# A change to a kernel

A Trainium2 kernel in raw Bass. Each change is traced through the code before it is run; then its result is given, and at the end why.

## The inputs

From the reference program:

~~~python
D_MODEL = 1024
BATCH = 1
SEQ = 256
DEPTH = 2
GRID_W = 64
CTX_LEN = 256
N_MIXERS = 3
D_FF = 4 * D_MODEL
DEEPNORM_ALPHA = (2 * DEPTH) ** 0.25
DEEPNORM_BETA = (8 * DEPTH) ** -0.25
LN_EPS = 1e-5
RMS_EPS = 1e-6
GLA_HEADS = 4
GLA_DK = D_MODEL // 2
GLA_DV = D_MODEL
GLA_HK = GLA_DK // GLA_HEADS
GLA_HV = GLA_DV // GLA_HEADS
GLA_RANK = 16
GLA_GATE_NORM = 16.0
GLA_CHUNK = 64
GLA_IN = 2 * GLA_DK + 2 * GLA_DV + 2 * GLA_RANK
SSD_DI = 2 * D_MODEL
SSD_HEADDIM = 64
SSD_HEADS = SSD_DI // SSD_HEADDIM
SSD_GROUPS = 8
SSD_REP = SSD_HEADS // SSD_GROUPS
SSD_STATE = 128
SSD_CONV = 5
SSD_CHUNK = 64
SSD_GN = SSD_GROUPS * SSD_STATE
SSD_CONV_DIM = SSD_DI + 2 * SSD_GN
SSD_IN = SSD_DI + SSD_CONV_DIM + 2 * SSD_HEADS
HY_ORDER = 2
HY_SHORT = 3
HY_EMB = 33
HY_FW = 64
HY_DECAY_TARGET = 1e-2
HY_FAST_DECAY = 0.3
HY_SLOW_DECAY = 1.5
HY_FILTER_GAIN = 0.05
HEAD_DIM = 64
ROPE_BASE = 10000.0
EPS = 1e-6
NEG_INF = -1e30
Q_BLOCK = 128
NA_HEADS = 8
NA_WIN_R = 8
NA_WIN_C = 16
def setup_inputs(seed=0):
    out = dict(first_inputs(seed))
    for name, value in second_inputs(seed + 1).items():
        if name != "x":
            out[name + "_2"] = value
    return out
def setup_inputs(seed=0):
    import zlib
    import numpy as np
    out = dict(_drawn_inputs(seed))
    spreads = {}
    factors = {'gla_b_a2': 5.122,
     'gla_norm': 8.0,
     'ssd_conv_b': 8.0,
     'ssd_d': 8.0,
     'ssd_norm': 8.0,
     'na_rpb_2': 8.0,
     'na_q_g_2': 8.0,
     'na_k_g_2': 8.0,
     'mla_cq_g_2': 8.0,
     'mla_ckv_g_2': 6.794,
     'mla_q_g_2': 8.0,
     'mla_k_g_2': 8.0,
     'diff_q_g_2': 8.0,
     'diff_k_g_2': 8.0,
     'diff_lk1_2': 5.045,
     'diff_lq2_2': 8.0,
     'diff_lk2_2': 3.063,
     'diff_subln_g_2': 3.768}
    for name, (base, spread) in spreads.items():
        noise = np.random.default_rng([zlib.crc32(name.encode()), seed]).standard_normal(out[name].shape)
        drawn = base * np.exp(spread * noise) if base else spread * noise
        out[name] = __import__('jax').numpy.asarray(drawn.astype(out[name].dtype))
    for name, factor in factors.items():
        out[name] = (out[name] * factor).astype(out[name].dtype)
    return out
~~~

## The kernel

This version passes the check below. Parts that the changes do not touch are left out, as marked.

~~~python
import math
from contextlib import ExitStack, contextmanager, nullcontext
import concourse.bass as bass
from concourse import mybir
from concourse.alu_op_type import AluOpType as ALU
F32 = mybir.dt.float32
F32R = mybir.dt.float32r
U8 = mybir.dt.uint8
ACT = mybir.ActivationFunctionType
AX_X = mybir.AxisListType.X
P = 128
D = 1024
KD = D // P
NCTX = 256
NLAT = 256
T = NCTX + NLAT
# ... lines 17 to 25 left out
GH, GDK, GDV = 4, 128, 256
# ... lines 27 to 44 left out
FIRST = 3
# ... lines 46 to 58 left out
class Build:
# ... lines 60 to 71 left out
        self.tiles = []
# ... lines 73 to 75 left out
        self.phases = {}
# ... lines 77 to 81 left out
    def sem(self, name):
        name = SHARED.get(name, name)
        if name not in self.sems:
            self.sems[name] = self.ctx.enter_context(self.nc.semaphore(name))
            self.total[name] = self.base[name] = 0
        return self.sems[name]
    def tick(self, name, by=1):
        sem = self.sem(name)
        self.total[SHARED.get(name, name)] += by * self.times
        return sem
    def nth(self, name, n):
        self.sem(name)
        return self.base[SHARED.get(name, name)] + n
# ... lines 95 to 130 left out
        self.phases[phase] = (first, len(sources), t0, len(self.tiles) - t0)
# ... lines 132 to 137 left out
        self.phases[phase] = (len(self.slots), 0, g, 1)
# ... lines 139 to 163 left out
    def round_weights(self, act, upto):
        upto = min(upto, len(self.slots) - 1)
        for n in range(self.next_split["act"], upto + 1):
            if self.slots[n][3]:
                if self.round_nth[n] > RING:
                    name, count = self.split_release[self.round_nth[n] - 1 - RING]
                    act.wait_ge(self.sem(name), count)
                act.wait_ge(*self.weights_in(n))
                act.activation(self.part(self.whi_r, n), self.slot(n), ACT.Copy)\
                    .then_inc(self.tick("weights_rounded"), 1)
        self.next_split["act"] = max(self.next_split["act"], upto + 1)
# ... lines 175 to 184 left out
    def passes(self, n, cols, parts):
        hi, lo = self.part(self.whi_r, n), self.part(self.wlo_r, n)
# ... lines 187 to 191 left out
    def passes_by_token(self, n, parts):
        hi, lo = self.part(self.whi_r, n), self.part(self.wlo_r, n)
# ... lines 194 to 201 left out
        _, engine, nth = self.tiles[g]
# ... lines 203 to 220 left out
    def first_products(self, pe, n, g, cols, beside=None):
# ... lines 222 to 224 left out
        for k in range(KD):
# ... lines 226 to 228 left out
            for j, (a, e) in enumerate(cols):
                hi, lo = self.part(self.whi_r, n + j)[:, k, :], self.part(self.wlo_r, n + j)[:, k, :]
                xh, xl = self.input((a, e))(k)
                for i, (l, r) in enumerate(((hi, xh), (hi, xl), (lo, xh))):
# ... lines 233 to 236 left out
    def part_products(self, pe, n, g, cols, ks, start, stop):
        for k in ks:
            if not start:
                pe.wait_ge(self.sem("input_split"), self.nth("input_split", k + 1))
            for j in range(FIRST):
# ... lines 242 to 244 left out
                hi, lo = self.part(self.whi_r, n + j)[:, k, :], self.part(self.wlo_r, n + j)[:, k, :]
                xh, xl = self.input(cols)(k)
                for i, (l, r) in enumerate(((hi, xh), (hi, xl), (lo, xh))):
# ... lines 248 to 263 left out
    def first_products_by_token(self, pe, phase):
        s0, _, t0, _ = self.phases[phase]
        for s in range(VS):
            n = s0 + s
            hi, lo = self.part(self.whi_r, n), self.part(self.wlo_r, n)
            pe.wait_ge(*self.weights_split(n))
            for i in range(VK):
                k = s * VK + i
                pe.wait_ge(self.sem("input_split"), self.nth("input_split", k + 1))
                for j in range(TT):
                    xh, xl = self.tokens(k, j)
                    self.product(pe, t0 + j, lambda x: x, [(xh, hi[:, i, :]), (xl, hi[:, i, :]), (xh, lo[:, i, :])],
                                 first=k == 0, last=k == KD - 1, frees=i == VK - 1 and j == TT - 1)
    def tokens(self, k, j):
        return self.UH_r[:, k, j * P:(j + 1) * P], self.UL_r[:, k, j * P:(j + 1) * P]
    def sb(self, stack, name, shape, dt=F32):
        self.names[name] = self.names.get(name, -1) + 1
        if self.names[name]:
            name += f"_{self.names[name]}"
        return stack.enter_context(self.nc.sbuf_tensor(name, shape, dt))
def run_lengths(width, step):
    return [(a, min(a + step, width)) for a in range(0, width, step)]
def build(nc, d, out, dump=None, until=99):
    ctx = ExitStack()
    with ctx:
# ... lines 289 to 316 left out
        with ExitStack() as late:
            input_parts(b, late, False)
# ... lines 319 to 336 left out
def make_plan(b):
    d = b.dram
    def tiles(w, k):
# ... lines 340 to 346 left out
    def feature_major(phase, w, engine="act", low="pool", banks=BANKS):
        s = tiles(w, KD)
# ... lines 349 to 365 left out
    feature_major("gla_out", d["gla_w_out"][0], "dve", "dve")
# ... lines 367 to 381 left out
    def mix(l, r):
        a, u = g0 + r * D, d["w_br_2"][l, r]
        gate = tiles(d["w_in_2"][l][:, a:a + D], KD)
# ... lines 385 to 388 left out
    for l in range(DEPTH):
# ... lines 390 to 393 left out
        s = [x for a, e in ((1536, 1920), (1920, 2176), (2208 - P, 2208), (z0 + BW, z0 + 2 * BW)) for x in tiles(w[:, a:e], KD)]
# ... lines 395 to 423 left out
def ada_copy(b, act, phase, r, bank):
    g = b.phases[phase][2] + r
    before = ADA_ROUND[phase] + r
# ... lines 427 to 429 left out
    act.activation(b.ada_flat[:], b.psum[:, bank, :], ACT.Copy).then_inc(b.reads_out(g), 1)
# ... lines 431 to 458 left out
class VectorSums:
# ... lines 460 to 505 left out
    def copy_sums(self, act, g):
# ... lines 507 to 510 left out
        act.activation(b.ada_flat[:], b.psum[:, self.SUM, :], ACT.Copy).then_inc(b.tick("group_flat"), 1)
# ... lines 512 to 522 left out
    def copy_vector(self, act, g):
# ... lines 524 to 527 left out
        act.activation(b.ada_vec[:, 0:KD, :].rearrange("p (h t) v -> p h t v", h=2), self.turned(), ACT.Copy)\
            .then_inc(b.tick("group_copied"), 1)
    def finish(self, engine, g, copied):
# ... lines 531 to 540 left out
        at = where[1] + ((3 if blk else 6) * l + vec) * KD
        bias = b.cols[:, where[0], at:at + KD].rearrange("p (h t) -> p h t", h=2).unsqueeze(3).broadcast_to([P, 2, KD // 2, 2])
# ... lines 543 to 695 left out
def input_parts(b, st, raw=None):
    b.UH = b.sb(st, "input_hi", [P, KD, T])
    b.UL = b.sb(st, "input_lo", [P, KD, T])
    b.UH_r, b.UL_r = b.UH[:].bitcast(F32R), b.UL[:].bitcast(F32R)
    if raw is not False:
        b.raw = b.sb(st, "input_raw", [P, 2, T]) if raw is None else raw
# ... lines 702 to 713 left out
def round_input(b, act, k, seg):
    act.wait_ge(b.sem("modulated"), b.nth("modulated", k + 1))
    act.activation(b.UH_r[:, k, seg[0]:seg[1]], b.raw[:, k % 2, seg[0]:seg[1]], ACT.Copy)\
        .then_inc(b.tick("input_rounded"), 1)
def split_input(b, dve, k, seg):
    dve.wait_ge(b.sem("input_rounded"), b.nth("input_rounded", k + 1))
    dve.tensor_tensor(b.UL_r[:, k, seg[0]:seg[1]], b.raw[:, k % 2, seg[0]:seg[1]], b.UH[:, k, seg[0]:seg[1]],
# ... lines 721 to 737 left out
class LayerSums:
    SHIFT, SUM, SQUARES = 4, 5, 6
    RING = 4
    def __init__(self, b, st, l, gate, seg, g0, late, rate=None, sq=None, acc=None):
# ... lines 742 to 760 left out
    def tensor_last(self, pe):
# ... lines 762 to 772 left out
        add(self.SUM, self.tile(KD - 1), False).then_inc(b.tick("layer_summed"), 1)
        pe.wait_ge(b.sem("tile_squared"), b.nth("tile_squared", KD))
        add(self.SQUARES, self.sq[:, (KD - 1) % self.RING, :], False).then_inc(b.tick("layer_summed"), 1)
    def scalar(self, act, m):
        b = self.b
        if m == 0:
            act.wait_ge(b.sem("mean_spread"), b.nth("mean_spread", 1))
            act.activation(self.shift[:], b.psum[:, self.SHIFT, 0:self.n], ACT.Copy, scale=1.0 / P)\
# ... lines 781 to 823 left out
def layer_norm_stage(b, l, i, seg, dst, follow=None, room=None, bring=None):
# ... lines 825 to 829 left out
    w0 = (2 * l + i) * KD
    st = ExitStack()
    with st:
# ... lines 833 to 838 left out
        def wide(c):
            return b.cols[:, c[0], c[1] + w0:c[1] + w0 + KD].unsqueeze(2).broadcast_to([P, KD, 2])
        def tile(k):
            return b.H1[:, k, a:e]
        with b.stage() as block:
            @block.sync
            def _(sp):
# ... lines 846 to 849 left out
                else:
                    b.load(sp, q0 + FIRST - 1 + RAW)
# ... lines 852 to 875 left out
            def _(act):
# ... lines 877 to 884 left out
                for k in range(KD):
                    act.wait_ge(b.sem("scaled"), b.nth("scaled", k + 1))
# ... lines 887 to 893 left out
                    else:
                        act.activation(dst[:, k, a:e], tile(k), ACT.Identity, bias=column(b, C_LNB, w0 + k),
                                       scale=column(b, C_LNG, w0 + k)).then_inc(b.tick("layer_normed"), 1)
                        if k >= 2:
                            act.wait_ge(b.sem("square_added"), b.nth("square_added", k - 1))
                        act.activation(sq[:, k % 2, :], tile(k), ACT.Square, bias=column(b, C_LNB, w0 + k),
                                       scale=column(b, C_LNG, w0 + k)).then_inc(b.tick("norm_squared"), 1)
            @block.vector
            def _(dve):
                def centre(k):
                    dve.tensor_tensor(tile(k), tile(k), b.psum[:, MEAN, 0:n], ALU.subtract).then_inc(b.tick("centred"), 1)
                def scale(k):
                    dve.wait_ge(b.sem("centred"), b.nth("centred", k + 1))
                    dve.tensor_tensor(tile(k), tile(k), b.psum[:, RATE, 0:n], ALU.mult).then_inc(b.tick("scaled"), 1)
                mu, mm, var = (stat[:, j, 0:nt] for j in range(3))
                dve.wait_ge(b.sem("layer_summed"), b.nth("layer_summed", -1))
# ... lines 910 to 913 left out
                dve.wait_ge(b.sem("layer_summed"), b.nth("layer_summed", 0))
# ... lines 915 to 932 left out
                if follow:
                    split_input(b, dve, KD - 1, seg)
            @block.gpsimd
            def _(pool):
                if follow:
                    sh, sc = (0, KD) if follow[1] == 0 else (3 * KD, 4 * KD)
                    pool.wait_ge(b.sem("vectors_shifted"), b.all("vectors_shifted"))
                    pool.tensor_tensor(gains[:, 0], b.mod1[:, follow[0], sc:sc + KD, :], wide(C_LNG), ALU.mult)
                    pool.tensor_tensor(gains[:, 1], b.mod1[:, follow[0], sc:sc + KD, :], wide(C_LNB), ALU.mult)\
                        .then_inc(b.tick("gains_ready"), 1)
                    pool.wait_ge(b.sem("gains_ready"), b.nth("gains_ready", 1))
                    pool.tensor_tensor(gains[:, 1], gains[:, 1], b.mod1[:, follow[0], sh:sh + KD, :], ALU.add)\
                        .then_inc(b.tick("gains_ready"), 1)
                    b.split_weights(pool, "pool", follow[2] + RING - 1)
def finish_layer(b, l, seg, dst):
# ... lines 948 to 950 left out
    st = ExitStack()
    with st:
        second = l == 0
        if second:
            input_parts(b, st)
# ... lines 956 to 976 left out
        layer_norm_stage(b, l, 0, seg, b.H1, (l, 1, u0, t0, [seg] * FIRST), None, None if second else bring_tokens)
        with b.stage() as block:
# ... lines 979 to 1005 left out
            def _(pe):
# ... lines 1007 to 1014 left out
                for i in range(2):
                    for j in range(0 if i else FIRST, HT):
# ... lines 1017 to 1022 left out
                        if not second and i == 0 and FIRST <= j < FIRST + KD // 2:
                            turn_tokens(2 * (j - FIRST))
                            turn_tokens(2 * (j - FIRST) + 1)
# ... lines 1026 to 1046 left out
            def _(act):
                def round_hidden(i, j):
                    act.wait_ge(b.sem("squared"), b.nth("squared", i * HT + j + 1))
                    act.activation(hid_hi_r[:, j, :], hid[:, j % NH, :], ACT.Copy).then_inc(b.tick("hidden_rounded"), 1)
                def context(i, j):
                    if i == 0 and FIRST < j <= FIRST + KD // 2:
                        for k in range(2 * (j - FIRST - 1), 2 * (j - FIRST)):
                            act.wait_ge(b.sem("tile_turned"), b.nth("tile_turned", k + 1))
                            act.activation(b.H2[:, k, 0:NCTX], b.psum[:, 4 + k % 4, 0:NCTX], ACT.Copy)\
                                .then_inc(b.tick("tile_copied"), 1)
                    if i == 0 and FIRST < j <= FIRST + KD:
                        k = j - FIRST - 1
# ... lines 1059 to 1067 left out
                    if i and 1 <= j <= KD:
                        k = j - 1
                        act.wait_ge(b.sem("scaled"), b.nth("scaled", k + 1))
                        act.activation(b.UH_r[:, k, 0:NCTX], context_raw[:, k % 2, :], ACT.Identity, bias=b.mod2[:, 0, k, 1:2])\
                            .then_inc(b.tick("input_rounded"), 1)
# ... lines 1073 to 1104 left out
            def _(pool):
# ... lines 1106 to 1108 left out
                else:
                    b.split_weights(pool, "pool", n0 + FIRST - 1)
            @block.vector
            def _(dve):
# ... lines 1113 to 1116 left out
                def context(i, j):
                    if i == 0 and FIRST < j <= FIRST + KD:
                        k = j - FIRST - 1
# ... lines 1120 to 1130 left out
                    if i and 2 <= j <= KD + 1:
                        k = j - 2
                        dve.wait_ge(b.sem("input_rounded"), b.nth("input_rounded", k + 1))
                        dve.scalar_tensor_tensor(b.UL_r[:, k, 0:NCTX], context_raw[:, k % 2, :], b.mod2[:, 0, k, 1:2],
                                                 b.UH[:, k, 0:NCTX], ALU.add, ALU.subtract).then_inc(b.tick("input_split"), 1)
                    if i and j < KD:
                        if j >= 2:
                            dve.wait_ge(b.sem("input_split"), b.nth("input_split", j - 1))
                        dve.scalar_tensor_tensor(context_raw[:, j % 2, :], b.H2[:, j, 0:NCTX], b.mod2[:, 0, KD + j, 1:2],
                                                 context_rate[:], ALU.mult, ALU.mult).then_inc(b.tick("scaled"), 1)
# ... lines 1141 to 1159 left out
                            if second:
                                vectors.add(dve, HT + 2 * m)
                                vectors.add(dve, HT + 2 * m + 1)
                sums.vector(dve, (lambda m: m < 5 and [vectors.add(dve, 6 * KD + n) for n in range(2 * m - 2, 2 * m) if n >= 0])
                            if second else None)
    if dst is not None:
        layer_norm_stage(b, l, 1, seg, dst)
def gla_layer(b):
    st = ExitStack()
    with st:
        qk = b.sb(st, "gla_qk", [P, GH, 2, T])
        v = b.sb(st, "gla_v", [P, TT, D])
        gate = b.sb(st, "gla_gate", [P, KD, T])
        cum = b.sb(st, "gla_cum", [P, 2, GH, T])
        qT, kT = qk[:, :, 0, :], qk[:, :, 1, :]
        stat = b.sb(st, "gla_stat", [P, GH, TT])
        oT = qk[:].rearrange("p h a t -> p (h a) t")
        room = [x[:].rearrange(s) for x, s in ((qk, "p h a t -> p (h a t)"), (v, "p t n -> p (t n)"),
                                               (gate, "p k t -> p (k t)"), (cum, "p z h t -> p (z h t)"))]
        gla_project(b, qT, kT, v, gate, cum, room)
        gla_core(b, qk, v, cum, oT, stat)
        gla_out(b, oT, gate, stat)
def add_squares(b, pe, bank, sq):
    for vt in range(2):
        for t in range(TT):
            ins = pe.matmul(b.psum[:, bank, t:t + 1], sq[:, vt, t * P:(t + 1) * P], b.ones[:, 0:1],
                            start=vt == 0 and t == 0, stop=vt == 1 and t == TT - 1, skip_group_check=True)
    ins.then_inc(b.tick("square_added"), 1)
def gla_project(b, qT, kT, v, gate, cum, room):
    d = b.dram
    st = ExitStack()
    with st:
        input_parts(b, st)
        aT = b.sb(st, "gla_a", [2 * GRANK, T])
        wa = b.sb(st, "gla_wa", [2 * GRANK, 2, GH * GDK])
# ... lines 1195 to 1202 left out
        with b.stage() as block:
            a0, _, at, _ = b.phases["gla_a"]
            q0, _, qt, _ = b.phases["gla_qk"]
            v0, _, vt, _ = b.phases["gla_v0"]
# ... lines 1207 to 1229 left out
            def _(pe):
                front.tensor(pe)
                b.first_products_by_token(pe, "gla_v0")
                def logits(n):
                    z, h = n // GH, n % GH
                    if n == 0:
                        pe.wait_ge(*b.evacuated(at))
# ... lines 1237 to 1266 left out
            def _(act):
# ... lines 1268 to 1288 left out
                for j in range(TT):
                    b.round_weights(act, b.last_slot(vt + j) + AHEAD)
                    act.wait_ge(b.sem("product_done"), vt + j + 1)
                    act.activation(v[:, j, 0:512], b.bank(vt + j), ACT.Copy).then_inc(b.reads_out(vt + j), 1)
                b.round_weights(act, a0 + AHEAD)
                act.wait_ge(b.sem("product_done"), at + 1)
                act.activation(aT[:], b.bank(at)[P - 2 * GRANK:P, :], ACT.Copy).then_inc(b.reads_out(at), 1)
                for s in range(2):
                    for j in range(4):
# ... lines 1298 to 1301 left out
                        act.activation(dst, b.bank(g), ACT.Copy, scale=GDK ** -0.5 if s == 0 else 1.0)\
# ... lines 1303 to 1320 left out
            def _(dve):
# ... lines 1322 to 1330 left out
                def sum_gates(n):
                    z, h = n // GH, n % GH
# ... lines 1333 to 1343 left out
                for n in range(RING - 1, end):
                    gated = n - 3 * RING
                    if 0 <= gated < 2 * GH:
                        sum_gates(gated)
                    b.split_weights(dve, "dve", n)
                    for m in range(ADDED[n - 1], ADDED[n]):
                        vectors.add(dve, m)
# ... lines 1351 to 1356 stand in the diff
                        start=t == 0, stop=t == TT - 1, skip_group_check=True)
    ins.then_inc(b.tick("rate_spread"), 1)
def gla_core(b, qk, v, cum, oT, stat):
    d = b.dram
    qT, kT = qk[:, :, 0, :], qk[:, :, 1, :]
# ... lines 1362 to 1369 left out
    st = ExitStack()
    with st:
        score = b.sb(st, "gla_score", [P, 2, TT, P])
# ... lines 1373 to 1385 left out
        middles = b.sb(st, "gla_middles", [P, 2, 2, GH, CH])
        vec = b.ada_vec[:].rearrange("p (q t) v -> p q t v", q=4)
        wide_masks = b.H2[:, 0:3, :].rearrange("p a t -> p (a t)").rearrange("p (z n k) -> p z n k", z=2, k=P)
        _, _, vt, _ = b.phases["gla_v1"]
# ... lines 1390 to 1395 left out
        def crossed(x, start, step, s, stride=None):
            return bass.AP(x.tensor, x.offset + start, [x.ap[0], [step, 2], [2 * s, T // (2 * s)], [stride, s]])
# ... lines 1398 to 1404 left out
        def subtract_next(dve, o, h):
            o, x, y = o, cum[:, 0, h, :], cum[:, 1, h, :]
            step = y.offset - x.offset
            dve.tensor_tensor(bass.AP(o.tensor, o.offset + 1, [o.ap[0], [-1, 2], [2, T // 2]]),
                              bass.AP(x.tensor, x.offset + 1, [x.ap[0], [step - 1, 2], [2, T // 2]]),
                              bass.AP(x.tensor, x.offset, [x.ap[0], [step + 1, 2], [2, T // 2]]),
# ... lines 1411 to 1421 left out
        with b.stage() as block:
# ... lines 1423 to 1431 left out
            def _(pe):
# ... lines 1433 to 1473 left out
                def outputs(h):
# ... lines 1475 to 1480 left out
                    for vt in range(2):
                        o = b.psum[:, OUT[vt], :]
                        for t in range(TT):
                            pe.matmul(o[:, t * P:(t + 1) * P], v[:, t, h * GDV + vt * P:h * GDV + (vt + 1) * P],
                                      score[:, h % 2, t, :], start=t == 0, stop=False, skip_group_check=True)
                        for z in range(2):
                            for i in range(1, CH):
                                c = ORDER[z][i]
                                ins = pe.matmul(o[:, c * P:(c + 1) * P], state[:, z, i - 1, vt * P:(vt + 1) * P],
# ... lines 1490 to 1493 left out
                for h in range(GH):
# ... lines 1495 to 1519 left out
                addends(GH - 1, 2)
                ada_turn(b, pe, "ada_core", 1, TURNED)
                pe.wait_ge(b.sem("rates_ready"), b.nth("rates_ready", 1))
                pe.wait_ge(b.sem("score_taken"), b.nth("score_taken", GH * NL))
                spread_rate(b, pe, stat, 0)
                spread_rate(b, pe, stat, 1)
                outputs(GH - 1)
# ... lines 1527 to 1529 left out
            def _(act):
# ... lines 1531 to 1535 left out
                def half_edges():
                    for z in range(2):
                        middle = cum[:, z, :, :].rearrange("p h (c r) -> p h c r", r=P)[:, :, :, P // 2 - 1 + z]
                        for i in range(2):
                            ins = act.activation(middles[:, i, z], middle, ACT.Copy, scale=(2 * i - 1) * INV)
                    ins.then_inc(b.tick("hat_edges"), 1)
                def half_factors(h, i):
# ... lines 1543 to 1546 left out
                    for z in range(2):
                        for c in range(CH):
                            at = c * P + (1 - z if i == 0 else z) * P // 2
                            cols = slice(at, at + P // 2)
# ... lines 1551 to 1560 left out
                def hats(h):
                    for z in range(2):
                        edge = cum[:, z, h, :].rearrange("p (c r) -> p c r", r=P)[:, :, (P - 1) * (1 - z)]
                        ins = act.activation(edges[:, z, :], edge, ACT.Copy, scale=INV)
# ... lines 1565 to 1575 left out
                        act.activation(qhT[:, h % 2, z, :], cum[:, z, h, :], ACT.Exp, scale=INV)\
                            .then_inc(b.tick("hat_factors"), 1)
                def copy_keys(h, z):
                    act.wait_ge(b.sem("key_hat_turned"), b.nth("key_hat_turned", 2 * h + z + 1))
                    if h:
# ... lines 1581 to 1588 stand in the diff
                def square_output(h):
                    act.wait_ge(b.sem("output_copied"), b.nth("output_copied", 2 * h + 2))
                    if h:
                        act.wait_ge(b.sem("square_added"), b.nth("square_added", h))
                    for vt in range(2):
                        act.activation(sq[:, vt, :], oT[:, 2 * h + vt, :], ACT.Square).then_inc(b.tick("tile_squared"), 1)
                def copy_sums(h):
                    act.wait_ge(b.sem("square_added"), b.nth("square_added", h + 1))
                    act.activation(stat[:, h, :], b.psum[:, OUT[0], 0:TT], ACT.Copy).then_inc(b.tick("sums_copied"), 1)
                def copy_vectors(r):
# ... lines 1599 to 1601 left out
                    act.activation(vec, ada_turned(b, TURNED), ACT.Copy).then_inc(b.tick("vectors_copied"), 1)
# ... lines 1603 to 1607 left out
                for j in range(TT):
                    act.wait_ge(b.sem("product_done"), vt + j + 1)
                    act.activation(v[:, j, 512:D], b.bank(vt + j), ACT.Copy).then_inc(b.reads_out(vt + j), 1)
                for h in range(GH):
                    for n in range(NL):
                        if n == NL - 1 and h + 1 < GH:
# ... lines 1614 to 1616 left out
                        if n < 2 and h + 1 < GH:
# ... lines 1618 to 1620 left out
                        if n == 3 and h:
                            copy_output(h - 1)
# ... lines 1623 to 1628 left out
                        if n in (4, 5):
                            copy_keys(h, n - 4)
                        if (h, n) in SUMS_OUT:
                            ada_copy(b, act, "ada_core", SUMS_OUT[h, n], ADA)
                act.wait_ge(b.sem("sums_copied"), b.nth("sums_copied", GH - 1))
# ... lines 1634 to 1641 stand in the diff
                    pool.wait_ge(b.sem("vectors_copied"), b.nth("vectors_copied", r + 1))
                    ada_finish(b, pool, 1 + r, vec)
                for r in range(2):
                    finish_vectors(r)
            @block.vector
            def _(dve):
# ... lines 1648 to 1708 left out
                for h in range(GH):
                    for n in range(NL):
# ... lines 1711 to 1722 left out
                        elif n == NR - 1 and h + 1 < GH:
# ... lines 1724 to 1726 left out
                take_score(GH - 1, NI - 1)
                states(GH - 1, 1)
                states(GH - 1, 2)
                dve.wait_ge(b.sem("deviation_ready"), b.nth("deviation_ready", 1))
                dve.reciprocal(stat[:, 0:GH - 1, :], stat[:, 0:GH - 1, :]).then_inc(b.tick("rates_ready"), 1)
def gla_out(b, oT, gate, stat):
    st = ExitStack()
    with st:
        input_parts(b, st, False)
        squares = b.sb(st, "gla_squares", [P, 4, T])
        sums = LayerSums(b, st, 0, 2, ALL, b.phases["gla_out"][2], FIRST, sq=squares)
        with b.stage() as block:
# ... lines 1739 to 1744 stand in the diff
                b.stream(sp, "gla_out")
            @block.tensor
            def _(pe):
                def last_head(k):
                    if k == 1:
                        pe.wait_ge(b.sem("squared"), b.nth("squared", 2))
                        add_squares(b, pe, SUM, squares)
# ... lines 1752 to 1755 left out
                b.first_products(pe, w0, wt, [ALL] * FIRST, last_head)
                pe.wait_ge(*b.weights_split(w0 + FIRST))
                pairs = b.passes(w0 + FIRST, slice(0, P), b.input(ALL))
                b.product(pe, wt + FIRST, lambda x: x, pairs[0:3 * KD // 2], last=False, frees=False)
                sums.tensor_shift(pe)
                b.product(pe, wt + FIRST, lambda x: x, pairs[3 * KD // 2:], first=False)
                for j in range(FIRST + 1, KD):
                    b.products(pe, "gla_out", j, ALL, b.input(ALL))
                sums.tensor_last(pe)
            @block.scalar
            def _(act):
# ... lines 1767 to 1780 stand in the diff
                        for j in range(FIRST):
                            sums.scalar(act, j)
                    elif m > FIRST:
                        sums.scalar(act, m - 1)
                sums.scalar(act, KD - 1)
            @block.vector
            def _(dve):
                def gated(m):
# ... lines 1789 to 1791 left out
                        dve.wait_ge(b.sem("tile_squared"), b.nth("tile_squared", 0))
                    dve.tensor_tensor(oT[:, m, :], oT[:, m, :], gate[:, m, :], ALU.mult).then_inc(b.tick("gated"), 1)
                def scaled(m):
                    dve.wait_ge(b.sem("gated"), b.nth("gated", m + 1))
                    dve.wait_ge(b.sem("rate_spread"), b.nth("rate_spread", m // 2 + 1 - LAST))
# ... lines 1797 to 1813 stand in the diff
                        dve.reciprocal(stat[:, LAST, :], stat[:, LAST, :]).then_inc(b.tick("rates_ready"), 1)
                    if m + 2 < KD:
# ... lines 1816 to 1822 stand in the diff
    st = ExitStack()
    with st:
        xs = b.sb(st, "ssd_x", [P, TT, SDI])
        bt = b.sb(st, "ssd_b", [P, NCTX // P, SG * SN])
        bT, cT = b.H2[:, :, NCTX:T], b.H1[:, :, 0:NCTX]
# ... lines 1828 to 1840 left out
def ssd_project(b, xs, bt, bT, cT, z, s, tok, dskip, rows, pick, unit, hide):
# ... lines 1842 to 1849 left out
    st = ExitStack()
    with st:
        conv = b.sb(st, "ssd_conv", [P, NC, T])
        input_parts(b, st, conv[:, 0:2, :])
# ... lines 1854 to 1857 left out
        layer_norm_stage(b, 0, 1, ALL, b.H1, (1, 0, d0, dtile, [ALL] + [LAT] * (FIRST - 1)), tri[:, 0])
        with b.stage() as block:
# ... lines 1860 to 1867 left out
            def _(pe):
                for m in range(FIRST - 1, zn):
# ... lines 1870 to 1892 left out
            def _(act):
# ... lines 1894 to 1898 left out
                act.activation(dx[:], b.bank(dtile)[P - R:P, :], ACT.Copy).then_inc(b.reads_out(dtile), 1)
# ... lines 1900 to 1918 left out
                act.activation(pick_r[0:R, :], b.ident[0:R, 0:R], ACT.Copy)
                act.activation(pick_r[R:P, :], b.ident[R:P, R:P], ACT.Copy)
                act.activation(unit_r, b.ident[:], ACT.Copy).then_inc(b.tick("picks_ready"), 1)
# ... lines 1922 to 1924 left out
                act.activation(rows_r[0:R, :], raw[:, 0:3 * P], ACT.Copy)
                act.activation(wt[:, 0:NCTX], wt[:, 0:NCTX], ACT.Exp, scale=-1.0).then_inc(b.tick("decay_factors"), 1)
                def copy(m):
# ... lines 1928 to 1930 left out
                    act.activation(dst, b.psum[:, 4 + m % 4, 0:n * P].rearrange("p (t f) -> p t f", t=n), ACT.Copy)\
# ... lines 1932 to 2007 left out
def ssd_core(b, xs, bt, bT, cT, y, gates, s, tok, dskip, rows, pick, unit, hide, power):
# ... lines 2009 to 2019 left out
    st = ExitStack()
    with st:
# ... lines 2022 to 2035 left out
        with b.stage() as block:
# ... lines 2037 to 2150 left out
            def _(act):
                act.wait_ge(b.sem("cum_ready"), b.nth("cum_ready", 0))
                for h in range(SH // 2):
                    ins = act.activation(work[:, 3, h * SHD:(h + 1) * SHD], xs[:, 1, h * SHD:(h + 1) * SHD], ACT.Copy,
                                         scale=tok[:, 5, SH + h:SH + h + 1])
                ins.then_inc(b.tick("weighted_act"), 1)
                def copy_state(i):
                    act.wait_ge(b.sem("state_made"), b.nth("state_made", i + 1))
                    z, a = i // 2, i % 2 * SDI // 2
                    act.activation(s[:, z, a:a + SDI // 2], psum[:, z * SDI + a:z * SDI + a + SDI // 2], ACT.Copy)\
                        .then_inc(b.tick("state_copied"), 1)
                def squares(g):
# ... lines 2163 to 2169 left out
                for g in range(SG):
                    if g >= NE:
                        act.wait_ge(b.sem("mixed"), b.nth("mixed", g - NE + 1))
                    if g > NE:
                        squares(g - NE - 1)
# ... lines 2175 to 2184 left out
                    if g == SG - 1:
                        ada_copy(b, act, "ada_scan", 0, ADA)
                        act.wait_ge(b.sem("vectors_turned"), b.nth("vectors_turned", 1))
                        act.activation(vec, ada_turned(b, ADA), ACT.Copy).then_inc(b.tick("vectors_copied"), 1)
                for g in range(SG - NE - 1, SG):
                    squares(g)
# ... lines 2191 to 2259 left out
def ssd_out(b, y, s, power):
    NF = SDI // P
    st = ExitStack()
    with st:
# ... lines 2264 to 2271 left out
        with b.stage() as block:
            w0, _, wt, wn = b.phases["ssd_out"]
# ... lines 2274 to 2278 left out
            def _(pe):
                def passes(s):
                    k0 = s % 2 * KD
                    return b.passes(w0 + s, slice(0, P), lambda k: (yh_r[:, k0 + k, :], yl_r[:, k0 + k, :]))
                def first_product(f):
                    s, k = f // KD, f % KD
                    pe.wait_ge(b.sem("output_split"), b.nth("output_split", f + 1))
                    if k == 0:
                        pe.wait_ge(*b.weights_split(w0 + s))
# ... lines 2288 to 2296 left out
                for s in range(2, 2 * wn):
                    pe.wait_ge(*b.weights_split(w0 + s))
# ... lines 2299 to 2303 left out
            def _(act):
                b.round_weights(act, w0 + 1)
                act.wait_ge(b.sem("mixed"), b.nth("mixed", 0))
                for f in range(NF):
                    act.wait_ge(b.sem("mixed_gated"), b.nth("mixed_gated", f // 2 + 1 - SG))
                    act.activation(yh_r[:, f, :], feature(f), ACT.Copy, scale=column(b, C_SSDN, f))\
                        .then_inc(b.tick("output_rounded"), 1)
                b.round_weights(act, w0 + 2)
# ... lines 2312 to 2321 left out
            def _(dve):
# ... lines 2323 to 2326 left out
                b.split_weights(dve, "dve", w0 + 1)
                for f in range(NF):
                    split_output(f)
                b.split_weights(dve, "dve", w0 + 2)
# ... lines 2331 to 2335 left out
def attention_layer(b, l, out):
    last = l == DEPTH - 1
    seg = LAT if last else ALL
    st = ExitStack()
    with st:
        o = b.sb(st, "att_o", [P, 3, BW // P, T])
        with ExitStack() as heads:
# ... lines 2343 to 2346 left out
            with ExitStack() as latent:
                at = b.nc.sbuf_base
                n = {"q": qk, "k": b.sb(latent, "mla_k", [P, MLH, T]), "v": m["v"], "z": o[:, 1], "spare": o[:, 2, 0:2]}
                with ExitStack() as ranks:
                    size = QL // P * T
                    c = {"cq": [b.nc.alloc_sbuf_tensor_at(f"mla_cq_{x}_{l}", [P, QL // P, T], F32, offset=at + 4 * size * i)
                                for i, x in enumerate(("hi", "lo"))],
                         "ckv": [b.sb(ranks, f"mla_ckv_{x}", [P, KVL // P, T]) for x in ("hi", "lo")],
# ... lines 2355 to 2365 left out
def input_norm(b, l):
# ... lines 2367 to 2372 left out
    st = ExitStack()
    with st:
# ... lines 2375 to 2377 left out
        with b.stage() as block:
# ... lines 2379 to 2382 left out
            def _(pe):
# ... lines 2384 to 2394 left out
                else:
                    spread()
                    b.first_products(pe, n0, g0, [LAT] * FIRST)
            @block.scalar
            def _(act):
# ... lines 2400 to 2404 left out
                for u, ((c, d), v, k) in enumerate(units):
                    act.wait_ge(b.sem("scaled"), b.nth("scaled", u + 1))
                    act.activation(b.UH_r[:, k, c:d], raw[:, u % 2, :], ACT.Identity, bias=b.mod2[:, l, k, v:v + 1])\
                        .then_inc(b.tick("input_rounded"), 1)
            @block.vector
            def _(dve):
                def split(u):
                    (c, d), v, k = units[u]
                    dve.wait_ge(b.sem("input_rounded"), b.nth("input_rounded", u + 1))
                    dve.scalar_tensor_tensor(b.UL_r[:, k, c:d], raw[:, u % 2, :], b.mod2[:, l, k, v:v + 1], b.UH[:, k, c:d],
                                             ALU.add, ALU.subtract).then_inc(b.tick("input_split"), 1)
# ... lines 2416 to 2418 left out
                for u, ((c, d), v, k) in enumerate(units):
                    if u >= 2:
                        dve.wait_ge(b.sem("input_split"), b.nth("input_split", u - 1))
                    dve.scalar_tensor_tensor(raw[:, u % 2, :], b.H2[:, k, c:d], b.mod2[:, l, KD + k, v:v + 1],
                                             b.psum[:, RATE, c:d], ALU.mult, ALU.mult).then_inc(b.tick("scaled"), 1)
                    if u:
                        split(u - 1)
                split(len(units) - 1)
# ... lines 2427 to 2443 left out
def deviation_for_norm(b, act, n, rstd, rows, cols, width):
    act.wait_ge(b.sem("square_added"), b.nth("square_added", n + 1))
    if n >= 2:
        act.wait_ge(b.sem("normed"), b.nth("normed", n - 1))
# ... lines 2448 to 2450 left out
def scale_for_norm(b, dve, n, x, rstd, rows, cols, gain):
# ... lines 2452 to 2456 left out
    dve.scalar_tensor_tensor(x, x, gain, r, ALU.mult, ALU.mult).then_inc(b.tick("normed"), 1)
def turn_for_rope(b, pe, n, turn, x):
    rows = turn.shape[0]
    pe.wait_ge(b.sem("normed"), b.nth("normed", n + 1))
# ... lines 2461 to 2472 left out
def project_heads(b, l, kind, seg, m):
# ... lines 2474 to 2476 left out
    st = ExitStack()
    with st:
# ... lines 2479 to 2490 left out
        with b.stage() as block:
            q0, _, qt, _ = b.phases[f"{kind}_qk{l}"]
            v0, _, vt, _ = b.phases[f"{kind}_v{l}"]
# ... lines 2494 to 2509 left out
            def _(pe):
                for n in range(8):
# ... lines 2512 to 2515 left out
                    if rope or n >= FIRST:
# ... lines 2517 to 2535 left out
            def _(act):
                b.round_weights(act, q0 + 1)
                for n in range(8):
                    b.round_weights(act, b.last_slot(qt + n) + AHEAD)
                    act.wait_ge(b.sem("product_done"), qt + n + 1)
                    act.activation(tile(n), b.bank(qt + n)[:, cols[n][0]:cols[n][1]], ACT.Copy)\
# ... lines 2542 to 2548 left out
                for j in range(TT):
                    act.wait_ge(b.sem("product_done"), vt + j + 1)
                    act.activation(m["v"][:, j, :], b.bank(vt + j), ACT.Copy).then_inc(b.reads_out(vt + j), 1)
# ... lines 2552 to 2584 left out
def project_latent(b, l, seg, m, c):
# ... lines 2586 to 2598 left out
    st = ExitStack()
    with st:
# ... lines 2601 to 2625 left out
        with b.stage() as block:
# ... lines 2627 to 2637 left out
            def _(pe):
# ... lines 2639 to 2698 left out
                def turn_unit(u):
# ... lines 2700 to 2703 left out
                    elif j in latent:
                        pe.wait_ge(b.sem("normed"), b.nth("normed", u + 1))
# ... lines 2706 to 2774 left out
            def _(dve):
# ... lines 2776 to 2822 left out
                def scale(u):
# ... lines 2824 to 2830 left out
                    if kind == "q":
                        dve.tensor_tensor(halves(y), made(u), halves(r.unsqueeze(2)).broadcast_to([P, 2, GH2, MQK]), ALU.mult)\
                            .then_inc(b.tick("unit_scaled"), 1)
                        if j in latent:
                            dve.wait_ge(b.sem("unit_scaled"), b.nth("unit_scaled", u + 1))
                            rope(y[:, :, TAIL], j - 2, 0)
                            dve.tensor_tensor(y[:, :, TAIL], tmp[:, 0], tmp[:, 1], ALU.add).then_inc(b.tick("normed"), 1)
# ... lines 2838 to 2862 left out
def attend_pairs(b, l, r, m, last, fill):
# ... lines 2864 to 2871 left out
    S = fill.steps // N
# ... lines 2873 to 2876 left out
    st = ExitStack()
    with st:
# ... lines 2879 to 2894 left out
        with b.stage() as block:
# ... lines 2896 to 2935 left out
            def _(pe):
# ... lines 2937 to 2970 left out
                if near:
                    pe.wait_ge(b.sem("normed"), b.nth("normed", 0))
# ... lines 2973 to 2994 left out
            def _(act):
# ... lines 2996 to 3011 left out
                if near:
                    act.wait_ge(b.sem("normed"), b.nth("normed", 0))
# ... lines 3014 to 3211 left out
def mix_tensor(b, pe, l, r, seg, oh_r, ol_r, nth, tiles=range(2 * KD)):
# ... lines 3213 to 3263 left out
def round_branch(b, act, o, oh_r, r, seg):
    act.activation(oh_r[:, :, seg[0]:seg[1]], o[:, r, :, seg[0]:seg[1]], ACT.Copy).then_inc(b.tick("branch_rounded"), 1)
# ... lines 3266 to 3274 left out
    S = fill.steps // N
# ... lines 3276 to 3289 left out
    st = ExitStack()
# ... lines 3291 to 3462 left out
def merge(b, l, seg, o, out):
    a, e = seg
    y = b.H1
    st = ExitStack()
    with st:
# ... lines 3468 to 3482 left out
        with b.stage() as block:
            first = b.phases[f"mix{l}_2"][0]
            w0, _, wt, _ = b.phases[f"merge{l}"]
# ... lines 3486 to 3526 left out
            def _(act):
# ... lines 3528 to 3532 left out
                for j in range(KD):
# ... lines 3534 to 3537 left out
                    act.activation(b.UH_r[:, j, a:e], y[:, j, a:e], ACT.Copy).then_inc(b.tick("input_rounded"), 1)
                def copy(j):
                    act.wait_ge(b.sem("tile_turned"), b.nth("tile_turned", j + 1))
                    act.activation(tok[:, :, j * P:(j + 1) * P], b.psum[:, 4 + j % 4, 0:NLAT].rearrange("p (t f) -> p t f", t=2),
                                   ACT.Copy).then_inc(b.tick("tile_copied"), 1)
# ... lines 3543 to 3562 left out
            def _(dve):
                b.split_weights(dve, "dve", first + 1)
                split_branch(b, dve, o, oh, ol_r, 2, seg, 1)
                def split_sum(j):
                    dve.wait_ge(b.sem("input_rounded"), b.nth("input_rounded", j + 1))
# ... lines 3568 to 3605 left out
    st = ExitStack()
# ... lines 3607 to 3668 left out
    for name, rot, at, width in (("mla", MROPE, MNOPE, MQK), ("diff", 64, 0, P)):
# ... lines 3670 to 3709 left out
~~~

## The check

Each version is built for the chip and then run in the instruction-level simulator with its race detector on. The run must end, and the outputs must be finite and agree with the reference within bounds. A version can fail by a data race, a semaphore race, a deadlock, NaN or inf, wrong values, a read of memory that it has not written, or a refusal by the build. The simulator fills memory that was never written with NaN and refuses most reads of bytes that still belong to an earlier tile. The race detector takes semaphore waits and drains, with what follows from them, as order. Queue order serves between TensorE's matmuls and transposes, except in the row-tile case below; on another engine it does not order a compute instruction's write after an earlier compute instruction's read, whatever the distance. It also counts as data races, when nothing orders them, two engines on one PSUM bank and 32-partition quadrant, reads included; two matmuls from different row tiles of one tiling mode into one bank and quadrant; and two Pool instructions in which different Q7 cores both read or both write the same 16 partitions, the cores being counted from each operand's start partition. A wait on an engine's compute instruction covers its earlier compute instructions. Most reads of SBUF or PSUM bytes last written under another tensor's name are refused, padding included.

## Change 1, to the kernel above

~~~diff
--- before.py
+++ after.py
@@ -1351,6 +1351,9 @@
                     if n in (3 * RING + 3, 5 * RING):
                         vectors.finish(dve, {15: 0, 20: 1}[n], False)
                 vectors.finish(dve, 2, False)
+def round_output(b, act, oT, m):
+    act.wait_ge(b.sem("normed"), b.nth("normed", m + 1))
+    act.activation(b.UH_r[:, m, :], oT[:, m, :], ACT.Copy).then_inc(b.tick("input_rounded"), 1)
 def spread_rate(b, pe, stat, h):
     for t in range(TT):
         ins = pe.matmul(b.psum[:, 4 + h, t * P:(t + 1) * P], stat[:, h, t:t + 1].broadcast_to([P, P]), b.ident[:],
@@ -1581,8 +1584,8 @@
                         act.wait_ge(b.sem("state_addend"), b.nth("state_addend", h * (CH - 1)))
                     act.activation(kh[:, z, :, :].rearrange("p t k -> p (t k)"), b.psum[:, TURNED, :], ACT.Copy)\
                         .then_inc(b.tick("key_hat_copied"), 1)
-                def copy_output(h):
-                    for vt in range(2):
+                def copy_output(h, tiles=(0, 1)):
+                    for vt in tiles:
                         act.wait_ge(b.sem("output_made"), b.nth("output_made", 2 * h + vt + 1))
                         act.activation(oT[:, 2 * h + vt, :], b.psum[:, OUT[vt], :], ACT.Copy)\
                             .then_inc(b.tick("output_copied"), 1)
@@ -1634,8 +1637,11 @@
                 act.activation(stat[:, 0:GH - 1, :], stat[:, 0:GH - 1, :], ACT.Sqrt, bias=b.eps[:, 1:2], scale=1.0 / GDV)\
                     .then_inc(b.tick("deviation_ready"), 1)
                 copy_vectors(1)
-                b.round_weights(act, b.phases["gla_out"][0])
-                copy_output(GH - 1)
+                b.round_weights(act, b.phases["gla_out"][0] + FIRST - 1)
+                round_output(b, act, oT, 0)
+                copy_output(GH - 1, (0,))
+                round_output(b, act, oT, 1)
+                copy_output(GH - 1, (1,))
             @block.gpsimd
             def _(pool):
                 def finish_vectors(r):
@@ -1739,6 +1745,7 @@
             w0, _, wt, _ = b.phases["gla_out"]
             LAST = GH - 1
             RATE = (4, 5, 6, 7)
+            EARLY = 2
             SUM = b.banks[wt + FIRST][0]
             @block.sync
             def _(sp):
@@ -1767,14 +1774,12 @@
                 act.wait_ge(b.sem("output_copied"), b.nth("output_copied", 0))
                 for vt in range(2):
                     act.activation(squares[:, vt, :], oT[:, 2 * LAST + vt, :], ACT.Square).then_inc(b.tick("squared"), 1)
-                b.round_weights(act, w0 + FIRST - 1)
-                for m in range(KD):
+                for m in range(EARLY, KD):
                     if m == 3:
                         act.wait_ge(b.sem("square_added"), b.nth("square_added", 1))
                         act.activation(stat[:, LAST, :], b.psum[:, SUM, 0:TT], ACT.Sqrt, bias=b.eps[:, 1:2], scale=1.0 / GDV)\
                             .then_inc(b.tick("deviation_ready"), 1)
-                    act.wait_ge(b.sem("normed"), b.nth("normed", m + 1))
-                    act.activation(b.UH_r[:, m, :], oT[:, m, :], ACT.Copy).then_inc(b.tick("input_rounded"), 1)
+                    round_output(b, act, oT, m)
                 for m in range(KD):
                     b.round_weights(act, w0 + m + AHEAD)
                     if m == FIRST:
@@ -1797,17 +1802,18 @@
                     dve.scalar_tensor_tensor(oT[:, m, :], oT[:, m, :], column(b, C_GLAN, m % 2), b.psum[:, RATE[m // 2], :],
                                              ALU.mult, ALU.mult).then_inc(b.tick("normed"), 1)
                 def split(m):
-                    dve.wait_ge(b.sem("input_rounded"), b.nth("input_rounded", m + 1))
+                    dve.wait_ge(b.sem("input_rounded"), b.nth("input_rounded", m + 1 - EARLY))
                     dve.tensor_tensor(b.UL_r[:, m, :], oT[:, m, :], b.UH[:, m, :], ALU.subtract).then_inc(b.tick("input_split"), 1)
                 gated(0)
                 gated(1)
                 gated(2)
                 b.split_weights(dve, "dve", w0)
                 scaled(0)
+                scaled(1)
                 b.split_weights(dve, "dve", w0 + 1)
-                scaled(1)
                 split(0)
                 b.split_weights(dve, "dve", w0 + FIRST - 1)
+                split(1)
                 for m in range(1, KD):
                     if m == 4:
                         dve.wait_ge(b.sem("deviation_ready"), b.nth("deviation_ready", 1))
@@ -1816,7 +1822,8 @@
                         gated(m + 2)
                     if m + 1 < KD:
                         scaled(m + 1)
-                    split(m)
+                    if m > 1:
+                        split(m)
                 dve.wait_ge(b.sem("vectors_shifted"), b.nth("vectors_shifted", 0))
                 sums.vector(dve)
 def ssd_layer(b):
~~~

### Trace

1. Hunks in order.
   - H1 adds `round_output`: wait `normed` m+1, write `b.UH_r[:, m, :]` from `oT[:, m, :]`, tick `input_rounded`.
   - H2 gives `copy_output` a `tiles` argument.
   - H3, at the tail of the ScalarE stream in `gla_core`, rounds weights up to slot w0+2, then runs round_output 0, the copy of head 3 vt 0, round_output 1, and the copy of vt 1.
   - H4 adds `EARLY = 2` in `gla_out`.
   - H5 removes two input roundings and the weight rounding from the ScalarE stream of `gla_out`.
   - H6 shifts the `input_rounded` count in `split`, and moves `scaled(1)` and `split(1)` earlier.
   - H7 skips the second `split(1)`.

2. Counts of `input_rounded`. Two ticks now occur while the core stage is written and six (m = 2..7) in `gla_out`. `nth` returns `self.base + n`. With the base of `gla_out` after the two core ticks, split(0) waits base-1, which is the first tick. split(1) waits base+0, the second. split(2) waits base+1, the third, and split(7) waits base+6, the eighth. The form matches other printed waits such as `b.nth("mixed_gated", f // 2 + 1 - SG)`. The base update is left out, but these numbers agree with that convention.

3. Counts of `normed`. In the core, round_output 0 waits base+1 and round_output 1 waits base+2. The ticks come from `scaled(0)` and `scaled(1)` in `gla_out`. If the core ticks `normed` nowhere, both bases are equal and the targets are right. No printed core line ticks it. round_output 2 in `gla_out` waits base+3, the tick of `scaled(2)`. The numbers hold.

4. Can ScalarE, still in the core stage, wait for VectorE in the next stage? A barrier between stages would make it a deadlock. Waits such as `b.nth("layer_summed", -1)` at a stage head, followed by `b.nth("layer_summed", 0)`, consume a previous stage piece by piece, which speaks for streams that run on without a barrier. `b.stage()` is left out, so this is an indication and no more.

5. Follow that dependency. `scaled(0)` waits `rate_spread` at 0+1-3 = -2. If three spreads tick in the core, this is the first, from `spread_rate(b, pe, stat, 0)`, which stands before `outputs(GH - 1)` on TensorE. It needs `rates_ready` 1, and VectorE ticks that at its core tail after `deviation_ready`, which ScalarE gives before the moved lines. `scaled(1)` uses the same head: 1//2+1-3 = -2. Neither needs the outputs of head 3 or their copies. VectorE first passes `b.split_weights(dve, "dve", w0)`, and H3 rounds that slot before the first new wait. `scaled(1)` now precedes the split of w0+1, which was rounded as well. No cycle is visible. Part of `gated` is left out, and a wait there on the last head's copies would close one; the printed lines do not show it.

6. Order of `gated` against the roundings. `scaled(m)` waits `gated` m+1 and writes `oT[:, m, :]`; ScalarE reads after `normed`. Tiles 0 and 1 are head 0, while the interleaved copies write tiles 6 and 7. There is no overlap in `oT`. The H7 loop runs scaled(2) at m=1 and skips its split, and at m=2 runs scaled(3), split(2). Each tile is split once, in order 0..7. That holds.

7. Which tensor is `b.UH_r` at H3? `input_parts` assigns `b.UH = b.sb(st, "input_hi", [P, KD, T])` and the bitcast view. `gla_project` calls it inside its own `with st:`, which ends before `gla_core(b, qk, v, cum, oT, stat)` runs. The printed lines of `gla_core` contain no `input_parts`. `gla_out` calls `input_parts(b, st, False)` after `gla_core` has returned. So the core's round_output emits an access through an older handle. Could the two share a name? `sb` counts the name up: `self.names[name] += ...` leads to `name += f"_{...}"`, so each call yields a fresh tensor. Even a hidden `input_parts` in the core would give a name different from the one `gla_out` makes.

8. Follow tile 0. ScalarE writes 512 fp32 per partition, 2048 bytes, under the old `input_hi` name. In `gla_out`, `split(0)` reads `b.UH[:, 0, :]` under the new name. H5 starts at `range(EARLY, KD)`, so nothing writes tiles 0 and 1 under the new name. If the stack allocation gives the same address, the bytes were last written under another tensor's name. If the address differs, the new tiles hold leftovers of other tensors or unwritten memory. Either way the read is refused. TensorE's first products on k = 0 and 1 meet the same bytes.

9. What do the stale writes land on? In `gla_project` the first allocation after `gla_layer`'s tensors is `input_hi`. In `gla_core` the first is `score`, [P, 2, 4, 128], 4096 bytes, with 2048 per half. With stack allocation, UH tile 0 lies on `score[:, 0]` and tile 1 on `score[:, 1]`. Head 2 used half 0, and `output_copied` 6 precedes, so tile 0 is ordered. Head 3 uses half 1 (3 % 2 = 1). round_output 1 comes after only `output_made` 2*3+0+1 = 7, so the vt = 1 matmuls, reading `score[:, h % 2, t, :]`, are unordered with that write. That is a data race too, and a matmul that came later would read bytes written under the `input_hi` name. This finding rests on the allocator reusing the base; step 8 needs no such assumption.

10. Remaining places. Moving the weight rounding to H3 can wait on `split_release` for ring slots. Those come from earlier products, and none of them is printed as depending on the new waits. The added reads and writes are ScalarE copies SBUF to SBUF in a float32r view, as before, so legality is unchanged. The squaring of head 3 in `gla_out` still follows `output_copied` 0, after both split copies.

11. Weighing. The counts and the rotation of the splits look sound. The handle does not: tiles 0 and 1 are written through a tensor that was released before the core, and read through one that is created after it. That refusal is met on every schedule at split(0), or earlier by a matmul on an overwritten `score`. The race on `score[:, 1]` is the near rival, since round_output 1 may run before split(0). A deadlock from a left-out wait in `gated` or a stage barrier is a smaller risk. The forecast is a refused read of bytes owned by another tensor's name.

Verdict before the run: it reads memory that it has not written, or goes out of bounds (chance of passing: 6 in 100).

### Result

The version failed with a data race.

~~~text
RaceCondition: Single-core race (core 0)
WRITE(input_hi) without proper synchronization with prior op READ(gla_score) which is PE instruction #1084, but this WRITE is only synchronized with PE instructions through #1083.
Prior Instruction I-2148 :  PE Matmult out=[dt.float32@psum_set+512:[[4096, 128], [1, 128]]] in=[dt.float32@gla_score_set+512:[[1024, 128], [1, 128]], dt.float32@gla_v_set+896:[[4096, 128], [1, 128]]] start_tensor_calc=True stop_tensor_calc=False tile_size=(128, 128) tile_position=(0, 0) 
Current Instruction I-2443 : ACT Activation wait:S[normed]>=2 out=[dt.float32r@input_hi_set+512:[[4096, 128], [1, 512]]] in=[dt.float32@gla_qk_set+512:[[4096, 128], [1, 512]], 0, 1, 0] func=ActivationFunctionType.Copy  update:S[input_rounded]++1
~~~

## Trying a fix

Step 9 already names this race: `input_hi` at `normed` 2 is round_output 1, and the unordered PE #1084 reads `gla_score` half 1 for head 3. Storage for both early parts must survive from core into `gla_out`; `v` and `cum` persist, and `cum` is finished.

~~~diff
--- before.py
+++ after.py
@@ -1169,7 +1169,8 @@
     with st:
         qk = b.sb(st, "gla_qk", [P, GH, 2, T])
-        v = b.sb(st, "gla_v", [P, TT, D])
+        store = b.sb(st, "gla_store", [P, 2 * KD, T])
+        cum = store[:, 0:KD, :].rearrange("p (z h) t -> p z h t", z=2)
+        v = store[:, KD:2 * KD, :].rearrange("p (t a) n -> p t (a n)", a=2)
         gate = b.sb(st, "gla_gate", [P, KD, T])
-        cum = b.sb(st, "gla_cum", [P, 2, GH, T])
         qT, kT = qk[:, :, 0, :], qk[:, :, 1, :]
         stat = b.sb(st, "gla_stat", [P, GH, TT])
@@ -1178,4 +1179,7 @@
                                                (gate, "p k t -> p (k t)"), (cum, "p z h t -> p (z h t)"))]
         gla_project(b, qT, kT, v, gate, cum, room)
+        plain, rounded = [x.rearrange("p (k a) t -> p k a t", a=2) for x in (store[:], store[:].bitcast(F32R))]
+        b.UH, b.UL = plain[:, :, 0, :], plain[:, :, 1, :]
+        b.UH_r, b.UL_r = rounded[:, :, 0, :], rounded[:, :, 1, :]
         gla_core(b, qk, v, cum, oT, stat)
         gla_out(b, oT, gate, stat)
@@ -1739,5 +1743,4 @@
     st = ExitStack()
     with st:
-        input_parts(b, st, False)
         squares = b.sb(st, "gla_squares", [P, 4, T])
         sums = LayerSums(b, st, 0, 2, ALL, b.phases["gla_out"][2], FIRST, sq=squares)
~~~

High and low tiles 0 to 3 now lie on `cum`, tiles 4 to 7 on `v`. The `normed` wait follows `deviation_ready` and `rate_spread`, hence the printed `cum` reads; later tiles follow `output_copied`. `split` writes no core scratch, and both stages share one name. No space is added. The risks are a left-out late read of `cum`, handle-only use of `v` or `cum`, and `gla_squares` moving to a lower address. The patch is more likely to pass than not. Chance of passing: 70 in 100.

The patched version was refused by the build.

~~~text
DOES NOT COMPILE: [INTERNAL_ERROR] [NCC_INLA001] Unhandled exception with message: === BIR verification failed ===
Reason: Instruction output is consumed by FP32r matmult I-2759 but is not rounded to FP32r
Instruction: I-61
Opcode: DMACopy
Instruction Source: (DMACopy: I-61)Source Kernel "kernel:"File "kernel.py",line 578
Output index: 0
Argument AP:
Access Pattern: [[8192,128],[1,2048]]
Offset: 4096
Memory Location: {gla_store}@SB<0,124864>(128x32768)#Internal DebugInfo: <gla_store||[128, 16, 512]>
~~~

### A second try, on top of the first

The build stops before simulation, so the run leaves the race and the first cause untested; the first patch itself fell short. I-61, a DMACopy, writes `gla_store` at offset 4096, 2048 elements per partition: the lower half of `v`, where `room` lent scratch to the projection. FP32r matmult I-2759 consumes the same memory location, because the patch made `b.UH_r` and `b.UL_r` views of `store`. The verifier wants every producer it ties to that matmult rounded, and an earlier DMA is not, although the parts later overwrite its bytes. The parts need a tensor of their own that only the two FP32r writers fill, on the same dead bytes. The kernel has that form: `at = b.nc.sbuf_base`, then `alloc_sbuf_tensor_at` for `mla_cq`. A fresh allocation could overrun SBUF or meet live core scratch.

~~~diff
--- before.py
+++ after.py
@@ -1169,5 +1169,7 @@
     with st:
         qk = b.sb(st, "gla_qk", [P, GH, 2, T])
+        at = b.nc.sbuf_base
         store = b.sb(st, "gla_store", [P, 2 * KD, T])
+        parts = b.nc.alloc_sbuf_tensor_at("gla_parts", [P, 2 * KD, T], F32, offset=at)
         cum = store[:, 0:KD, :].rearrange("p (z h) t -> p z h t", z=2)
         v = store[:, KD:2 * KD, :].rearrange("p (t a) n -> p t (a n)", a=2)
@@ -1179,5 +1181,5 @@
                                                (gate, "p k t -> p (k t)"), (cum, "p z h t -> p (z h t)"))]
         gla_project(b, qT, kT, v, gate, cum, room)
-        plain, rounded = [x.rearrange("p (k a) t -> p k a t", a=2) for x in (store[:], store[:].bitcast(F32R))]
+        plain, rounded = [x.rearrange("p (k a) t -> p k a t", a=2) for x in (parts[:], parts[:].bitcast(F32R))]
         b.UH, b.UL = plain[:, :, 0, :], plain[:, :, 1, :]
         b.UH_r, b.UL_r = rounded[:, :, 0, :], rounded[:, :, 1, :]
~~~

Only `round_output` and `split` write `gla_parts`, both through float32r views, so its matmults see rounded producers alone. The bytes and their order stay as in the first patch, and every part is written under that name before it is read. The risks are `sbuf_base` differing from the start of `store`, a late left-out access to `cum`, which would now be refused by name, and the still unsimulated race. The printed `mla_cq` precedent makes passing more likely than not. Chance of passing: 72 in 100.

The patched version passed the check.

The run confirms that the verifier accepts `gla_parts` and that the race is gone in the simulator; the patched version was not run on a chip. The patch cures the fault: both early tiles go to finished `cum` bytes, and the interleaved order stays. Nothing of the change is given up. That no left-out line uses those bytes of `cum` later rests on this run. Against the build's refusal, the second patch changes only the tensor name under which the parts are held; their bytes and their writers are those of the first patch. That the refused DMA came from "where `room` lent scratch to the projection" is a guess, since its line is left out.

## Why change 1 failed

The check demands that another engine's write be ordered after earlier reads of the same bytes. Before the change, both roundings came in `gla_out`, after the `output_made` waits of `copy_output(GH - 1)` on ScalarE, which put them behind all of head 3's products. For FP32r, the build also demands that each output it ties to such a matmult be rounded. On a chip the race could do harm: the architecture page of the Trainium skill calls unsynchronised concurrent access to the same memory a real hazard, and vt 1 products could use overwritten scores.

The trace in hindsight. Step 9 found the reported pair, but step 11 ranked it second, calling the refusal "met on every schedule at split(0)", and the verdict followed the refusal. VectorE issues `scaled(1)`, then `b.split_weights(dve, "dve", w0 + 1)`, then `split(0)`. Tile 1's write needs the `normed` tick of `scaled(1)`, and nothing makes it wait for `split(0)`. Once the shared base is granted, the missing order was no less certain than the refusal, and `score` being the first printed allocation made that base likely.

The stale handle of steps 7 and 8 is a sound second fault that no run reported. The patched version lacks it, since one pair of views is made before the core and `gla_out` makes no new one.

No step visited the write of `b.UL_r` in `split(0)`. It used to follow all head 3 copies; among the printed waits on ScalarE it now follows nothing later than tile 0's rounding, so under a fresh `input_lo` its bytes needed the same check against core tensors still in use. Step 6 checked overlap only in `oT`. The patched version moves the early low tiles onto `cum` as well.

To carry over. When a write is moved ahead of the end of a stage, map its destination bytes onto the tensors live there and check that a wait, or other order that the check accepts, puts the earlier reads and writes of those bytes before it. Do not rank a refusal above a found race without an edge that puts the refused read first.
